# A change to a kernel

A Trainium2 kernel in raw Bass. Each change is traced through the code before it is run; then its result is given, and at the end why.

## The inputs

From the reference program:

~~~python
D_MODEL = 1024
BATCH = 1
SEQ = 512
DEPTH = 2
CHUNK = 64
N_A = max(1, DEPTH // 2)
N_B = DEPTH - N_A
GDN_HEADS = 8
GDN_HEAD_DIM = 128
GDN_WIDTH = GDN_HEADS * GDN_HEAD_DIM
CONV_WIDTH = 4
SB_HEADS = 16
SB_HEAD_DIM = 64
SB_WIDTH = SB_HEADS * SB_HEAD_DIM
Q_BLOCK = 128
EPS = 1e-6
DEPTH_2 = 1
HEAD_DIM = 64
MIX_WIDTH = D_MODEL
FOURIER_WIDTH = MIX_WIDTH // 2
ATTN_WIDTH = MIX_WIDTH - FOURIER_WIDTH
N_FOURIER_GROUPS = FOURIER_WIDTH // HEAD_DIM
N_SLOTS = ATTN_WIDTH // HEAD_DIM
DILATED_CONFIGS = ((128, 1), (512, 4), (2048, 16))
N_CFG = len(DILATED_CONFIGS)
N_ATTN_HEADS = N_SLOTS * N_CFG
QKV_WIDTH = N_ATTN_HEADS * HEAD_DIM
IN_WIDTH = 2 * FOURIER_WIDTH + 3 * QKV_WIDTH + ATTN_WIDTH
SPLIT_POINTS = tuple(int(p) for p in np.cumsum([FOURIER_WIDTH, FOURIER_WIDTH, QKV_WIDTH, QKV_WIDTH, QKV_WIDTH]))
NORM_EPS = 1e-6
MASK_VALUE = -1e30
_drawn_inputs = setup_inputs
def setup_inputs(seed=0):
    out = dict(first_inputs(seed))
    for name, value in second_inputs(seed + 1).items():
        if name != "x":
            out[name + "_2"] = value
    return out
def setup_inputs(seed=0):
    import zlib
    import numpy as np
    out = dict(_drawn_inputs(seed))
    spreads = {}
    factors = {'norm_g': 7.386,
     'b_ada': 2.792,
     'o_gain_a': 8.0,
     'kv_norm_g': 8.0,
     'b_ada_kv': 8.0,
     'k_gain': 8.0,
     'q_gain_b': 8.0,
     'norm_w_2': 6.51,
     'q_norm_w_2': 8.0,
     'k_norm_w_2': 8.0}
    for name, (base, spread) in spreads.items():
        noise = np.random.default_rng([zlib.crc32(name.encode()), seed]).standard_normal(out[name].shape)
        drawn = base * np.exp(spread * noise) if base else spread * noise
        out[name] = __import__('jax').numpy.asarray(drawn.astype(out[name].dtype))
    for name, factor in factors.items():
        out[name] = (out[name] * factor).astype(out[name].dtype)
    return out
~~~

## The kernel

This version passes the check below. Parts that the changes do not touch are left out, as marked.

~~~python
from contextlib import ExitStack
import numpy as np
import concourse.bass as bass
from concourse import mybir
F32 = mybir.dt.float32
F32R = mybir.dt.float32r
BF16 = mybir.dt.bfloat16
I32 = mybir.dt.int32
ALU = mybir.AluOpType
ACT = mybir.ActivationFunctionType
LN_EXP = "natural_log_exp_and_others"
T, D = 512, 1024
KD = D // 128
NT = T // 128
HG, CH = 8, 64
# ... lines 16 to 28 left out
def constants():
    p = np.arange(128)[:, None]
    c = np.arange(128)[None, :]
    same = (p // CH) == (c // CH)
# ... lines 33 to 45 left out
    for n, b in enumerate(LEVELS):
        even = np.arange(CH)[(np.arange(CH) // b) % 2 == 0][None, :]
# ... lines 48 to 78 left out
def mixer_stack(nc, x, c, norm_g, w_ada, b_ada, w_in_a, conv_w_a, a_log_a, dt_bias_a, o_gain_a, w_out_a,
# ... lines 80 to 82 left out
    with ctx:
        def sb(name, shape, dt=F32, scope=None):
            return (scope or ctx).enter_context(nc.sbuf_tensor(name, shape, dt))
        def sem(name):
            return ctx.enter_context(nc.semaphore(name))
# ... lines 88 to 99 left out
        gt = sb("gt", [128, 16, 32])
# ... lines 101 to 103 left out
        def C(name):
            return cs[:, _C[name][0]:_C[name][1]]
        ident, ones, onesbd, tri = C("ident"), C("ones"), C("onesbd"), C("tri")
        epsc = C("eps")
        with ExitStack() as scope:
# ... lines 109 to 126 left out
            Sst = sb("Sst", [128, HG, 128], F32, scan_scope)
            Sgl = sb("Sgl", [128, HG, 128], F32, scan_scope)
            vnew = sb("vnew", [128, HG // 2, 128], F32, scan_scope)
            osb = sb("osb", [128, HG, 128], F32, scan_scope)
            scan_scope.close()
        with ExitStack() as scope:
            egt = sb("egt", [128, 2, 512], F32, scope)
# ... lines 134 to 141 stand in the diff
            with ExitStack() as s2:
                ada_a = sb("ada_a", [128, 4, 2048], F32, s2)
            with ExitStack() as s2:
                hA_hi = sb("hA_hi", [128, KD, T], F32R, s2)
                hA_lo = sb("hA_lo", [128, KD, T], F32R, s2)
            with ExitStack() as s2:
                xa = sb("xa", [128, HG, NT, 2, CH], F32, s2)
# ... lines 149 to 152 left out
            qkvT = sb("qkvT", [128, 24, T], F32, A)
# ... lines 154 to 164 left out
            V = sb("V", [128, NT, HG, 128], F32, A)
# ... lines 166 to 223 left out
        ps = ctx.enter_context(nc.psum_tensor("ps", [128, 8, 512], F32))
        dense = [ps[:, b, :] for b in range(4)]
        XT, attnT = xa[:, :, :, 0, :], xa[:, :, :, 1, :]
# ... lines 227 to 278 left out
        (cst_loaded, rows_loaded, small_loaded, cols_full, cols_ready, cact_ready, xt_full_act, xt_act,
         ada_done, mods_ready, sq_ready, sq_used, ss_read, r_ready, u_ready, hhi_ready, hlo_ready, wba_split,
         ba_full) = (sem(n) for n in (
# ... lines 282 to 284 left out
        ada_loaded = [sem(f"ada_loaded{u}") for u in range(2 * EARLY)]
        raw_loaded = [sem(f"raw_loaded{s}") for s in range(2)]
        hi_ready, lo_ready, half_done, dense_full = (sem(n) for n in ("hi_ready", "lo_ready", "half_done", "dense_full"))
        conv_step, conv_done, silu_done, zs_done, qkn_done = (sem(n) for n in (
            "conv_step", "conv_done", "silu_done", "zs_done", "qkn_done"))
        gate_dve, gate_act, gate_pe, gz_done = (sem(n) for n in ("gate_dve", "gate_act", "gate_pe", "gz_done"))
        (v_tp, v_evac, k_tp, k_evac, g_bc, kkqk, eg_t, dm_done, dec_done, qd_done, attn_done, nt_done, xt1_done, xin_done,
         x_evac, yi_init, y_full, yi_done, xn_full, w_full, w_evac) = (sem(n) for n in (
             "v_tp", "v_evac", "k_tp", "k_evac", "g_bc", "kkqk", "eg_t", "dm_done", "dec_done", "qd_done", "attn_done",
             "nt_done", "xt1_done", "xin_done", "x_evac", "yi_init", "y_full", "yi_done", "xn_full", "w_full", "w_evac"))
        (vn_full, vn_done, su_full, sg_done, s_done, o_full, o_evac, oss_done, or_done, y_done, y_tp, yhi_done,
         ylo_done) = (sem(n) for n in (
             "vn_full", "vn_done", "su_full", "sg_done", "s_done", "o_full", "o_evac", "oss_done", "or_done", "y_done",
             "y_tp", "yhi_done", "ylo_done"))
        res_done, kq_done, kqn_done, v_done, gate_done = (sem(n) for n in (
            "res_done", "kq_done", "kqn_done", "v_done", "gate_done"))
        (qk_full, abs_done, e_done, l_done, nlk_done, after_step, after_done, sfx_full, wt_done, pv_full, yb_done, ybhi_done,
         yblo_done) = (sem(n) for n in (
             "qk_full", "abs_done", "e_done", "l_done", "nlk_done", "after_step", "after_done", "sfx_full", "wt_done", "pv_full",
             "yb_done", "ybhi_done", "yblo_done"))
        (fc_loaded, wf_full, wbd_done, pf_full, pf_done, f_full, yf_done, va_zero, sco_full,
         sco_done, exp_done, pt_full, pt_done, wv_full, n_done, st_full, st_done, mixw_act, mixw_dve, pk_full, mixp_done,
         mixhi_done, mixlo_done, out2_done, stored) = (sem(n) for n in (
             "fc_loaded", "wf_full", "wbd_done", "pf_full", "pf_done", "f_full", "yf_done", "va_zero", "sco_full", "sco_done", "exp_done", "pt_full", "pt_done", "wv_full", "n_done", "st_full",
             "st_done", "mixw_act", "mixw_dve", "pk_full", "mixp_done", "mixhi_done", "mixlo_done", "out2_done", "stored"))
        bf_ready, mixt_done, row_done, mod_full = (sem(n) for n in ("bf_ready", "mixt_done", "row_done", "mod_full"))
# ... lines 311 to 317 stand in the diff
        picks_ready = sem("picks_ready")
        cz_done = sem("cz_done")
        sfx_first, abs_first = sem("sfx_first"), sem("abs_first")
        swapped = [sem(f"swapped{s}") for s in range(2)]
        v_moved = [sem(f"v_moved{s}") for s in range(2)]
        bias_loaded = [sem(f"bias_loaded{s}") for s in range(2)]
# ... lines 324 to 328 left out
        def heads(ap):
            return ap.rearrange("p (i h) -> p i h", h=HG)
        def shares():
            return gt[:, 7:9, :].rearrange("p a b -> p (a b)")
        def out_bank(b, t):
            return ps[:, t if b == 0 else (4, 6, 0, 1)[t], :]
        def tiles64(ap):
# ... lines 336 to 341 stand in the diff
        def side(n):
            return slice(64 * n, 64 * n + 64)
        def step_beta(ap):
            return ap.rearrange("p (i c k) -> p i c k", i=NT, c=2)
        def v_bank(h):
            return 1 if h == 1 else 4
        def k_bank(h):
            return 2 if h == 1 else 5
# ... lines 350 to 352 left out
        def att(n, at=0, end=1280):
            return att_a[:, n % 5, at:end] if n % 5 < 3 else att_b[:, n % 5 - 3, at:end]
        def logits(n, j, at=0):
# ... lines 356 to 360 left out
        def even(ap, b):
            return ap.rearrange("p i (n two b) -> p i n two b", two=2, b=b)[:, :, :, 0, :]
        def odd(ap, b):
            return ap.rearrange("p i (n two b) -> p i n two b", two=2, b=b)[:, :, :, 1, :]
# ... lines 365 to 439 left out
        def _(pool):
# ... lines 441 to 450 left out
                                       ALU.subtract).then_inc(lo_ready, 1)
            for d in (D_Z, D_Z + 1):
# ... lines 453 to 460 stand in the diff
            pool.wait_ge(cz_done, 1)
# ... lines 462 to 469 stand in the diff
                    if p:
                        pool.wait_ge(attn_done, h - 1)
                    pool.tensor_tensor(dec[:, s, :, :], C("decmask").unsqueeze(1).broadcast_to([128, NT, CH]),
                                       heads(gt[:, 7, :])[:, :, h].unsqueeze(2).broadcast_to([128, NT, CH]),
                                       ALU.subtract).then_inc(mc_done, 1)
            def decayed_queries(p):
                for s in range(2):
                    h = 2 * p + s
                    pool.wait_ge(eg_t, h + 1)
                    pool.wait_ge(kkqk, h + 1)
# ... lines 480 to 491 stand in the diff
            decayed_queries(0)
# ... lines 493 to 498 stand in the diff
                    restores(p + 1, (0, 1))
            pool.wait_ge(zs_done, 8)
            pool.wait_ge(small_loaded, 64)
            for t in range(NT):
                z = zs[:, t, :].rearrange("p (h n) -> p h n", h=HG)
                pool.tensor_tensor(z, z, ogain[:, :].unsqueeze(1).broadcast_to([128, HG, 128]),
                                   ALU.mult).then_inc(gz_done, 1)
            pool.wait_ge(gate_act, 9)
            for j in range(1, 2 * NT):
                if j < 2 * NT - 1:
                    for g in range(2):
# ... lines 510 to 512 left out
                        pool.tensor_tensor(Sgl[:, hs, :], Sst[:, hs, :], decay.unsqueeze(2).broadcast_to([128, 4, 128]),
                                           ALU.mult).then_inc(sg_done, 1)
                if j >= 3 and j % 2:
                    i = (j - 3) // 2
                    for g in range(2):
                        hs = slice(4 * g, 4 * g + 4)
                        pool.wait_ge(os_done, 2 * i + g + 1)
                        pool.tensor_tensor(osb[:, hs, :], osb[:, hs, :],
                                           zs[:, i, 512 * g:512 * g + 512].rearrange("p (h n) -> p h n", h=4),
                                           ALU.mult).then_inc(y_done, 1)
# ... lines 523 to 525 left out
            for d in range(D_OUTB, len(blocks)):
                if d == D_OUT2 + 1:
# ... lines 528 to 532 left out
                    for grp, sums in ((0, qA), (1, qB)):
                        for hp in range(4):
# ... lines 535 to 538 left out
                            if grp:
                                pool.tensor_tensor(sums[:, hp, :].rearrange("p (r a) -> p r a", r=NCLS),
                                                   sums[:, hp, :].rearrange("p (r a) -> p r a", r=NCLS),
                                                   g.rearrange("p (a r) -> p r a", r=NCLS),
                                                   ALU.mult).then_inc(gated_sums, 1)
                            else:
                                pool.tensor_tensor(sums[:, hp, :], sums[:, hp, :], g, ALU.mult).then_inc(gated_sums, 1)
# ... lines 546 to 553 left out
        def _(act):
# ... lines 555 to 577 left out
            def split_hi(d, s):
# ... lines 579 to 581 left out
                A(whi[:, s, :], raw[:, s, :], ACT.Copy).then_inc(hi_ready, 1)
# ... lines 583 to 605 left out
            def root_pair(g, summed):
                act.wait_ge(sq_used, summed)
                r_used(g - 1)
                first, second = rbuf[:, g % 2, :], rbuf[:, (g + 1) % 2, :]
                A(first, ssbank(g), ACT.Ln, scale=1.0 / 64, bias=epsc).then_inc(ss_read, 1)
# ... lines 611 to 616 left out
            def root_halves(g, summed):
# ... lines 618 to 620 left out
                first, second = rbuf[:, g % 2, :], rbuf[:, (g + 1) % 2, :]
# ... lines 622 to 629 left out
            def norm_hi(n, dst, shift):
                act.wait_ge(u_ready, n + 1)
                if shift is None:
                    A(dst, tmpu[:, n % 2, :], ACT.Copy).then_inc(hhi_ready, 1)
# ... lines 634 to 637 left out
            for i in range(NT):
                act.wait_ge(xt_full_act, i + 1)
                A(x_part(i, 0), x_bank(i, 0), ACT.Copy).then_inc(xt_act, 1)
# ... lines 641 to 652 left out
            A(wba_hi[:, :, :], wba[:, :, :], ACT.Copy).then_inc(wba_split, 1)
# ... lines 654 to 658 left out
            def qkv_block(i):
                for s in range(2):
                    act.wait_ge(raw_loaded[s], (i + (load_of["dense", 0] + 2)) * 16)
                    act.wait_ge(dense_full, i * 4 + (2 * s + 2))
                    A(whi[:, s, :], raw[:, s, :], ACT.Copy).then_inc(hi_ready, 1)
# ... lines 664 to 718 left out
            def head_rows(h):
                act.wait_ge(v_tp, h + 1)
                A(V[:, :, h, :], ps[:, v_bank(h), :].rearrange("p (i n) -> p i n", i=4), ACT.Copy).then_inc(v_evac, 1)
                act.wait_ge(k_evac, h + 1)
# ... lines 723 to 725 left out
                k.then_inc(kd_evac, 1)
# ... lines 727 to 729 left out
                if h < HG // 2:
                    last = A(egt[:, h % 2, :], ps[:, g_bank(h), :], ACT.Exp)
                else:
                    for c in range(2):
                        last = A(egt[:, h % 2, :].rearrange("p (i c n) -> p i c n", c=2, n=CH)[:, :, c, :],
                                 ps[:, g_bank(h), :].rearrange("p (i c n) -> p i c n", c=2, n=CH)[:, :, 1 - c, :], ACT.Exp)
                last.then_inc(eg_t, 1)
# ... lines 737 to 754 stand in the diff
                        elif lv == 1:
                            head_rows(2 * p + 3)
# ... lines 757 to 767 stand in the diff
            def o_rows(i, g):
                n = 2 * i + g
                act.wait_ge(o_full, n + 1)
                if i:
                    act.wait_ge(y_tp, n - 1)
                A(osb[:, 4 * g:4 * g + 4, :], ps[:, 4 + g, :].rearrange("p (h n) -> p h n", h=4),
                  ACT.Copy).then_inc(o_evac, 1)
# ... lines 775 to 799 left out
            def y_hi(i, g):
                act.wait_ge(y_tp, 2 * i + g + 1)
                A(yA_hi[:, 4 * g:4 * g + 4, 128 * i:128 * i + 128],
                  ps[:, 6 + g, :].rearrange("p (h n) -> p h n", h=4), ACT.Copy).then_inc(yhi_done, 1)
            act.wait_ge(w_full, HG)
# ... lines 805 to 863 left out
            for j in range(4):
                act.wait_ge(dense_full, 4 * D_VB + j + 1)
                A(Vb[:, j, 0:512], dense[j], ACT.Copy).then_inc(v_done, 1)
# ... lines 867 to 1041 left out
        def _(dve):
            STT, TT, copy = dve.scalar_tensor_tensor, dve.tensor_tensor, dve.tensor_copy
# ... lines 1044 to 1062 left out
            def early_mods(p):
# ... lines 1064 to 1072 left out
                STT(amul[:, 0, 2 * p:2 * p + 2], mods[:, 8 + 2 * p:10 + 2 * p], 1.0, cols1[:, 8 + 2 * p:10 + 2 * p],
                    ALU.add, ALU.mult).then_inc(mods_pair, 1)
            def low_parts(p):
                dve.wait_ge(mods_pair, 2 * p + 2)
                for k in (2 * p, 2 * p + 1):
# ... lines 1078 to 1080 left out
                    dve.tensor_scalar(tmpu[:, k % 2, :], xr[:, k, :], amul[:, 0, k:k + 1], mods[:, k:k + 1],
                                      ALU.mult, ALU.add).then_inc(u_ready, 1)
                    dve.wait_ge(u_ready, k + 1)
                    dve.wait_ge(hhi_ready, k + 1)
                    TT(hA_lo[:, k, :], tmpu[:, k % 2, :], hA_hi[:, k, :].bitcast(F32), ALU.subtract).then_inc(hlo_ready, 1)
# ... lines 1086 to 1091 left out
            TT(wba_lo[:, :, :], wba[:, :, :], wba_hi[:, :, :].bitcast(F32), ALU.subtract).then_inc(wba_split, 1)
# ... lines 1093 to 1096 left out
            def norm(n0, r, mul, shift, hi, lo):
                def low(k):
                    dve.wait_ge(hhi_ready, n0 + k + 1)
                    dve.wait_ge(u_ready, n0 + k + 1)
                    if shift is None:
                        TT(lo[:, k, :], tmpu[:, k % 2, :], hi[:, k, :].bitcast(F32), ALU.subtract).then_inc(hlo_ready, 1)
# ... lines 1103 to 1105 left out
                for k in range(KD):
                    if n0 + k >= 2:
                        dve.wait_ge(hlo_ready, n0 + k - 1)
                    STT(tmpu[:, k % 2, :], xT[:, k, :], mul[:, k:k + 1], r,
                        ALU.mult, ALU.mult).then_inc(u_ready, 1)
# ... lines 1111 to 1113 left out
            def conv_tile(i, j):
# ... lines 1115 to 1118 left out
                dve.tensor_scalar(y, src, tap(3), None, ALU.mult).then_inc(conv_step, 1)
                for n in (1, 2):
                    dve.wait_ge(conv_step, i * 12 + (3 * j + n))
                    STT(y[:, n:], src[:, 0:T - n], tap(3 - n), y[:, n:], ALU.mult, ALU.add).then_inc(conv_step, 1)
                dve.wait_ge(conv_step, i * 12 + (3 * j + 3))
                STT(y[:, 3:], src[:, 0:T - 3], tap(0), y[:, 3:], ALU.mult, ALU.add).then_inc(conv_done, 1)
# ... lines 1125 to 1133 left out
            def lengths(t0, t1):
                for t in range(t0, t1):
                    dve.wait_ge(r_ready, G_GDN + t + 1)
                    STT(qkvT[:, t, :], qkvT[:, t, :], 128.0 ** -0.5 if t < HG else 1.0, rbuf[:, (G_GDN + t) % 2, :],
                        ALU.mult, ALU.mult).then_inc(qkn_done, 1)
# ... lines 1139 to 1155 left out
            STT(heads(gt[:, 5, :]), heads(gt[:, 15, :]), -1.0, gt[:, 14, 0:8].unsqueeze(1).broadcast_to([128, NT, HG]),
                ALU.mult, ALU.mult).then_inc(gate_dve, 1)
# ... lines 1158 to 1161 left out
            dve.tensor_scalar(gt[:, 9, :], gt[:, 6, :], -1.0, None, ALU.mult).then_inc(gate_dve, 1)
# ... lines 1163 to 1166 left out
            m.then_inc(beta_done, 1)
# ... lines 1168 to 1171 left out
            TT(gt[:, 8, :], baps[:, 96:128], gt[:, 7, :], ALU.subtract).then_inc(gate_dve, 1)
            copy(gt[:, 12, :], baps[:, 128:160]).then_inc(gate_dve, 1)
            copy(gt[:, 13, :], baps[:, 160:192]).then_inc(gate_dve, 1)
            lengths(8, 16)
            def keys_scaled(h):
# ... lines 1177 to 1185 stand in the diff
                for c in range(2):
                    rs = slice(64 * c, 64 * c + 64)
                    m = TT(dec[rs, h % 2, :, :],
                           ps[rs, g_bank(h), :].rearrange("p (i c n) -> p i c n", c=2, n=CH)[:, :, c, :],
                           dec[rs, h % 2, :, :], ALU.add)
                m.then_inc(dm_done, 1)
            def first_inverse(h):
                dve.wait_ge(dec_done, h + 1)
# ... lines 1194 to 1212 stand in the diff
            for h in range(2):
                decay_exponents(h)
            for h in range(2):
                first_inverse(h)
                scores_decayed(h)
# ... lines 1218 to 1230 stand in the diff
                        elif lv == 1:
                            decay_exponents(2 * p + 2)
                            keys_scaled(2 * p + 3)
                        elif lv == 2:
                            decay_exponents(2 * p + 3)
                            first_inverse(2 * p + 2)
                        elif lv == 3:
# ... lines 1238 to 1247 left out
            STT(amul[:, 1, :], mods[:, 56:64], 1.0, cols1[:, 88:96], ALU.add, ALU.mult).then_inc(mods_ready, 1)
            STT(amul[:, 2, :], mods[:, 32:40], 1.0, cols1[:, 16:24], ALU.add, ALU.mult).then_inc(mods_ready, 1)
# ... lines 1250 to 1265 left out
            dve.wait_ge(w_evac, HG)
            dve.wait_ge(beta_done, 1)
            for j in range(2 * NT):
                i, c = divmod(j, 2)
                dve.wait_ge(vn_full, j + 1)
                TT(vnew[:, :, :], ps[:, c, :].rearrange("p (h n) -> p h n", h=4),
                   step_beta(gt[:, 2, :])[:, i, c, :].unsqueeze(2).broadcast_to([128, 4, 128]),
                   ALU.mult).then_inc(vn_done, 1)
                if j < 2 * NT - 1:
                    for g in range(2):
# ... lines 1276 to 1280 left out
                        else:
                            dve.wait_ge(sg_done, 2 * (j - 1) + g + 1)
                            TT(Sst[:, hs, :], su, Sgl[:, hs, :], ALU.add).then_inc(s_done, 1)
# ... lines 1284 to 1291 left out
            def residual(d, n, gate):
                for j in range(4):
                    m = (n + j) % 8
                    dve.wait_ge(dense_full, 4 * d + j + 1)
                    STT(xT[:, m, :], dense[j], mods[:, gate + m:gate + m + 1], xT[:, m, :],
                        ALU.mult, ALU.add).then_inc(res_done, 1)
# ... lines 1298 to 1314 left out
            def gained(g, n, dst, gain):
                for j in range(4):
                    dve.wait_ge(r_ready, g + j + 1)
                    dve.wait_ge(kq_done, n + j + 1)
                    STT(dst(j), dst(j), gain(j), rbuf[:, (g + j) % 2, :], ALU.mult, ALU.mult).then_inc(kqn_done, 1)
# ... lines 1320 to 1328 left out
            def yb(kt):
# ... lines 1330 to 1334 left out
                TT(ybt[:, kt % 2, :], ps[:, 6 + kt % 2, :], zsT[:, kt, :], ALU.mult).then_inc(yb_done, 1)
            def yb_low(kt):
                dve.wait_ge(ybhi_done, kt + 1)
                dve.wait_ge(yb_done, kt + 1)
                TT(yB_lo[:, kt, :], ybt[:, kt % 2, :], yB_hi[:, kt, :].bitcast(F32), ALU.subtract).then_inc(yblo_done, 1)
# ... lines 1340 to 1511 left out
        def _(pe):
# ... lines 1513 to 1753 left out
            for n, m in enumerate((tri, onesbd, C("half0"), C("half1"))):
# ... lines 1755 to 1757 left out
            TILES = [(i, c) for i in range(NT) for c in range(2)]
            def block64(bank, s, i, c):
                return ps[64 * c:64 * c + 64, bank, 256 * s + CH * i:256 * s + CH * i + CH]
            fill = [(a, s) for a in range(4, 16) for s in range(2)]
# ... lines 1762 to 1770 stand in the diff
                        last = mm(ps[side(n), bank, 128 * i:128 * i + 128],
                                  qkvT[:, t, 128 * i + 64 - 64 * n:128 * i + 128 - 64 * n], ident, start=True, stop=True)
                return last
            def head_turned(h):
                if h == 0:
                    pe.wait_ge(ss_read, G_B)
                elif h == 1:
                    pe.wait_ge(zs_done, 7)
                elif h % 2:
                    pe.wait_ge(v_evac, h)
                elif h == 2:
                    pe.wait_ge(nt_done, 2)
# ... lines 1783 to 1789 stand in the diff
                        pe.wait_ge(k_evac, h)
# ... lines 1791 to 1797 stand in the diff
                elif h == 1:
                    pe.wait_ge(zs_done, 8)
                else:
                    pe.wait_ge(eg_t, h)
                    pe.wait_ge(dm_done, h)
                    if h >= 4:
                        pe.wait_ge(w_evac, h - 2 - h % 2)
                for i in range(NT):
                    last = mm(ps[:, g_bank(h), 128 * i:128 * i + 128],
                              gt[:, 5, 8 * i + h:8 * i + h + 1].broadcast_to([128, 128]), tri, start=True, stop=True)
                last.then_inc(g_bc, 1)
            def keys_keys(h):
                if h % 2 == 0:
                    pe.wait_ge(v_evac, 1 if h == 0 else h + 2)
                for i, c in TILES:
                    ts = slice(128 * i + 64 * c, 128 * i + 64 * c + 64)
                    mm(block64(4, h % 2, i, half_of(h, c)), qkvT[:, 8 + h, ts], qkvT[:, 8 + h, ts], start=True, stop=True)
            def keys_queries(h):
                if h % 2 == 0:
                    pe.wait_ge(k_evac, h + 2)
                    pe.wait_ge(kd_evac, h + 2)
                for i, c in TILES:
                    ts = slice(128 * i + 64 * c, 128 * i + 64 * c + 64)
                    last = mm(block64(5, h % 2, i, half_of(h, c)), qkvT[:, 8 + h, ts], qkvT[:, h, ts], start=True, stop=True)
                last.then_inc(kkqk, 1)
            for h in range(2):
                head_turned(h)
                head_gates(h)
            for h in range(2):
                keys_keys(h)
            for h in range(2):
                keys_queries(h)
            filler()
# ... lines 1831 to 1888 stand in the diff
                        pe.wait_ge(w_evac, 2 * p)
                    for i, c in TILES:
                        rs = slice(64 * c, 64 * c + 64)
                        last = mm(ps[:, W_BANKS[s][c], CH * i:CH * i + CH],
                                  kbg[rs, h % 4, i, :], XT[rs, h, i, :], start=True, stop=True)
                    last.then_inc(w_full, 1)
# ... lines 1895 to 1901 stand in the diff
            pe.wait_ge(mods_ready, 1)
            def y_transposes(i, g):
# ... lines 1904 to 1907 left out
                for k in range(4):
                    last = pe.transpose(ps[:, 6 + g, 128 * k:128 * k + 128], osb[:, 4 * g + k, :], ident if g else C("swap"))
                last.then_inc(y_tp, 1)
            def chunk_values(i, c):
# ... lines 1912 to 1918 stand in the diff
                i, c = divmod(j, 2)
                cs128 = slice(128 * i + 64 * c, 128 * i + 64 * c + 64)
                rs = [side(half_of(4 * g, c)) for g in range(2)]
                other = [side(1 - half_of(4 * g, c)) for g in range(2)]
# ... lines 1923 to 2013 left out
            def qk(n):
                s, kt = n % 2, n // 2
                rs, other = slice(64 * s, 64 * s + 64), slice(64 - 64 * s, 128 - 64 * s)
# ... lines 2017 to 2047 left out
            def weighted(kt):
# ... lines 2049 to 2051 left out
                for j in range(NT):
                    for n in (2 * kt, 2 * kt + 1):
                        rs = slice(64 * (n % 2), 64 * (n % 2) + 64)
# ... lines 2055 to 2103 left out
            def window(grp, beside):
                pe.wait_ge(kqn_done, 24 + 16 * grp)
                def scores(n):
                    hp, t = divmod(n, 4)
                    ts = slice(128 * t, 128 * t + 128)
                    for e in range(2):
                        rs, bank = slice(64 * e, 64 * e + 64), ps[:, 4 + e, :]
# ... lines 2111 to 2292 left out
~~~

## The check

Each version is built for the chip and then run in the instruction-level simulator with its race detector on. The run must end, and the outputs must be finite and agree with the reference within bounds. A version can fail by a data race, a semaphore race, a deadlock, NaN or inf, wrong values, a read of memory that it has not written, or a refusal by the build. The simulator fills memory that was never written with NaN and refuses most reads of bytes that still belong to an earlier tile.

## Change 1, to the kernel above

~~~diff
--- before.py
+++ after.py
@@ -134,8 +134,9 @@
             dec = sb("dec", [128, 2, 4, CH], F32, scope)
             ntm = sb("ntm", [128, 4, 4, CH], F32, scope)
             xin = sb("xin", [128, 4, 4, CH], F32, scope)
-            yib = sb("yib", [128, 2, 2, 4, CH], F32, scope)
+            yib = sb("yib", [128, 2, 8, CH], F32, scope)
             kbg = sb("kbg", [128, 4, 4, 128], F32, scope)
+            x0 = sb("x0", [128, 4, 4, CH], F32, scope)
         hold = sb("hold", [128, 12288])
         assert hold is not None
         with ExitStack() as A:
@@ -311,7 +312,7 @@
         bat_done, rb_kept, kd_evac, xt_init = (sem(n) for n in ("bat_done", "rb_kept", "kd_evac", "xt_init"))
         gated_sums, sta_full, sta_done, yf_step = (sem(n) for n in ("gated_sums", "sta_full", "sta_done", "yf_step"))
         os_done, mc_done, rh_read = sem("os_done"), sem("mc_done"), sem("rh_read")
-        beta_done = sem("beta_done")
+        beta_done, xt_moved = sem("beta_done"), sem("xt_moved")
         x_tile = [sem(f"x_tile{i}") for i in range(NT)]
         xt_full_dve, xt_dve, rowsq_done, xr_done, mods_pair = (sem(n) for n in (
             "xt_full_dve", "xt_dve", "rowsq_done", "xr_done", "mods_pair"))
@@ -336,6 +337,10 @@
             return ap[:, 0:256].rearrange("p (i n) -> p i n", i=NT)
         def half_bank(bank, s):
             return ps[:, bank, 256 * s:256 * s + 256].rearrange("p (i n) -> p i n", i=NT)
+        def both(bank):
+            return ps[:, bank, :].rearrange("p (i n) -> p i n", i=2 * NT)
+        def of_pair(ap, h):
+            return ap[:, h:h + 2, :, :].rearrange("p h i n -> p (h i) n")
         W_BANKS = ((6, 1), (3, 2))
         def half_of(h, c):
             return c if h < HG // 2 else 1 - c
@@ -453,8 +458,9 @@
                 for s in range(2):
                     split_lo(d, s)
             identb = C("id64").unsqueeze(1).broadcast_to([128, NT, CH])
-            def restore(p, lv, s):
-                pool.tensor_copy(yib[:, s, (p + lv) % 2, :, :], identb).then_inc(yi_init, 1)
+            def restore(p, lv):
+                pool.tensor_copy(yib[:, (p + lv) % 2, :, :],
+                                 C("id64").unsqueeze(1).broadcast_to([128, 2 * NT, CH])).then_inc(yi_init, 1)
             pool.wait_ge(cst_loaded, 16)
             pool.wait_ge(hlo_ready, KD)
             pool.memset(cactz[:, :, :], 0.0).then_inc(cz_done, 1)
@@ -462,8 +468,8 @@
             pool.wait_ge(cact_ready, 1)
             pool.tensor_copy(cactz[:, :, 23:24], cact[:, :].unsqueeze(2)).then_inc(cz_done, 1)
             pool.wait_ge(dense_full, 4 * D_OUTA)
-            for h in range(HG):
-                pool.tensor_copy(XT[:, h, :, :], identb).then_inc(xt_init, 1)
+            for h in range(4):
+                pool.tensor_copy(x0[:, h, :, :], identb).then_inc(xt_init, 1)
             def masked_sums(p):
                 for s in range(2):
                     h = 2 * p + s
@@ -480,12 +486,11 @@
                     pool.tensor_tensor(qkvT[:, h, :], qkvT[:, h, :], egt[:, s, :], ALU.mult).then_inc(qd_done, 1)
             def restores(p, levels):
                 for lv in levels:
-                    for s in range(2):
-                        if lv >= 2:
-                            pool.wait_ge(xn_full, 10 * p + 2 * (lv - 2) + s + 1)
-                        elif p:
-                            pool.wait_ge(xn_full, 10 * (p - 1) + 2 * (lv + 3) + s + 1)
-                        restore(p, lv, s)
+                    if lv >= 2:
+                        pool.wait_ge(xn_full, 5 * p + lv - 1)
+                    elif p:
+                        pool.wait_ge(xn_full, 5 * (p - 1) + lv + 4)
+                    restore(p, lv)
             pool.wait_ge(gate_dve, 8)
             masked_sums(0)
             restores(0, (0, 1))
@@ -493,6 +498,11 @@
             for p in range(HG // 2):
                 if p < HG // 2 - 1:
                     masked_sums(p + 1)
+                if p < 2:
+                    for h in (2 * p, 2 * p + 1):
+                        pool.wait_ge(xin_done, h + 1)
+                        pool.wait_ge(xt_moved, h + 1)
+                        pool.tensor_copy(x0[:, h, :, :], identb).then_inc(xt_init, 1)
                 restores(p, (2, 3, 4))
                 if p < HG // 2 - 1:
                     decayed_queries(p + 1)
@@ -737,18 +747,23 @@
             def head_decays(h):
                 act.wait_ge(dm_done, h + 1)
                 A(dec[:, h % 2, :, :], dec[:, h % 2, :, :], ACT.Exp).then_inc(dec_done, 1)
+            def inverse_moved(h):
+                act.wait_ge(xt1_done, h + 1)
+                for n in range(2):
+                    last = A(XT[side(1 - n), h, :, :], x0[side(n), h % 4, :, :], ACT.Copy)
+                last.then_inc(xt_moved, 1)
             head_rows(0)
             head_rows(1)
-            head_decays(0)
-            head_decays(1)
+            for h in range(2):
+                head_decays(h)
+            for h in range(2):
+                inverse_moved(h)
             for p in range(HG // 2):
                 for lv, b in enumerate(LEVELS):
-                    for s in range(2):
-                        h = 2 * p + s
-                        act.wait_ge(xn_full, 10 * p + 2 * lv + s + 1)
-                        if lv < 4:
-                            A(even(xin[:, h % 4, :, :], b), even(half_bank(1 + s, 0), b), ACT.Copy).then_inc(x_evac, 1)
-                        A(odd(XT[:, h, :, :], b), odd(half_bank(1 + s, 1), b), ACT.Copy).then_inc(x_evac, 1)
+                    act.wait_ge(xn_full, 5 * p + lv + 1)
+                    if lv < 4:
+                        A(even(of_pair(xin, 2 * p % 4), b), even(both(1), b), ACT.Copy).then_inc(x_evac, 1)
+                    A(odd(of_pair(XT, 2 * p), b), odd(both(2), b), ACT.Copy).then_inc(x_evac, 1)
                     if p < HG // 2 - 1:
                         if lv == 0:
                             head_rows(2 * p + 2)
@@ -757,11 +772,13 @@
                             head_decays(2 * p + 2)
                         elif lv == 2:
                             head_decays(2 * p + 3)
+                        else:
+                            inverse_moved(2 * p + lv - 1)
                 for s in range(2):
                     h = 2 * p + s
                     act.wait_ge(w_full, h + 1)
                     for n, bank in enumerate(W_BANKS[s]):
-                        last = A(qkvT[:, 8 + h, :].rearrange("p (i c n) -> p i c n", c=2, n=CH)[:, :, half_of(h, n), :],
+                        last = A(qkvT[:, 8 + h, :].rearrange("p (i c n) -> p i c n", c=2, n=CH)[:, :, half_of(h, 1 - n), :],
                                  half_bank(bank, 0), ACT.Copy, scale=-1.0)
                     last.then_inc(w_evac, 1)
             junk, oss = arow, nmx
@@ -1177,9 +1194,10 @@
                 dve.wait_ge(k_tp, h + 1)
                 if h >= 4:
                     dve.wait_ge(w_full, h - 3)
-                TT(kbg[:, h % 4, :, :], ps[:, k_bank(h), :].rearrange("p (i n) -> p i n", i=NT),
-                   heads(gt[:, 10, :])[:, :, h].unsqueeze(2).broadcast_to([128, NT, 128]),
-                   ALU.mult).then_inc(k_evac, 1)
+                for n in range(2):
+                    m = TT(kbg[side(1 - n), h % 4, :, :], ps[side(n), k_bank(h), :].rearrange("p (i n) -> p i n", i=NT),
+                           heads(gt[side(n), 10, :])[:, :, h].unsqueeze(2).broadcast_to([64, NT, 128]), ALU.mult)
+                m.then_inc(k_evac, 1)
             def decay_exponents(h):
                 dve.wait_ge(eg_t, h + 1)
                 dve.wait_ge(mc_done, h + 1)
@@ -1194,19 +1212,19 @@
                 dve.wait_ge(kkqk, h + 2 - h % 2)
                 dve.wait_ge(gate_dve, 7)
                 if h >= 4:
-                    dve.wait_ge(y_full, 10 * (h // 2 - 1))
+                    dve.wait_ge(y_full, 5 * (h // 2 - 1))
                 for i in range(NT):
                     m = STT(ntm[:, h % 4, i, :], half_bank(4, h % 2)[:, i, :],
                             gt[:, 9, 8 * i + h:8 * i + h + 1], dec[:, h % 2, i, :], ALU.mult, ALU.mult)
                 m.then_inc(nt_done, 1)
                 dve.wait_ge(nt_done, h + 1)
                 dve.wait_ge(xt_init, h + 1)
-                dve.copy_predicated(XT[:, h, :, :], C("m1t").bitcast(I32).unsqueeze(1).broadcast_to([128, NT, CH]),
+                dve.copy_predicated(x0[:, h % 4, :, :], C("m1t").bitcast(I32).unsqueeze(1).broadcast_to([128, NT, CH]),
                                     ntm[:, h % 4, :, :]).then_inc(xt1_done, 1)
             def scores_decayed(h):
                 TT(attnT[:, h, :, :], half_bank(5, h % 2), dec[:, h % 2, :, :], ALU.mult).then_inc(attn_done, 1)
                 dve.wait_ge(xt1_done, h + 1)
-                dve.transpose(xin[:, h % 4, :, :], XT[:, h, :, :]).then_inc(xin_done, 1)
+                dve.transpose(xin[:, h % 4, :, :], x0[:, h % 4, :, :]).then_inc(xin_done, 1)
             dve.wait_ge(gate_act, 9)
             for h in range(2):
                 keys_scaled(h)
@@ -1218,13 +1236,11 @@
             for p in range(HG // 2):
                 for lv, b in enumerate(LEVELS):
                     mask = C("lev")[:, 32 * lv:32 * lv + 32].bitcast(I32).rearrange("p (n b) -> p n b", b=b)
-                    for s in range(2):
-                        dve.wait_ge(y_full, 10 * p + 2 * lv + 2)
-                        dve.wait_ge(yi_init, 10 * p + 2 * lv + s + 1)
-                        dve.copy_predicated(
-                            even(yib[:, s, (p + lv) % 2, :, :], b),
-                            mask.unsqueeze(1).broadcast_to([128, NT, 32 // b, b]),
-                            even(half_bank(0, s), b)).then_inc(yi_done, 1)
+                    dve.wait_ge(y_full, 5 * p + lv + 1)
+                    dve.wait_ge(yi_init, 5 * p + lv + 1)
+                    dve.copy_predicated(even(yib[:, (p + lv) % 2, :, :], b),
+                                        mask.unsqueeze(1).broadcast_to([128, 2 * NT, 32 // b, b]),
+                                        even(both(0), b)).then_inc(yi_done, 1)
                     if p < HG // 2 - 1:
                         if lv == 0:
                             keys_scaled(2 * p + 2)
@@ -1762,9 +1778,9 @@
             def filler():
                 if fill:
                     late_unit(*fill.pop(0))
-            def tokens_down(bank, t, h):
+            def tokens_down(bank, t, exchanged):
                 for i in range(NT):
-                    if h < HG // 2:
+                    if not exchanged:
                         last = pe.transpose(ps[:, bank, 128 * i:128 * i + 128], qkvT[:, t, 128 * i:128 * i + 128], ident)
                         continue
                     for n in range(2):
@@ -1783,7 +1799,7 @@
                     pe.wait_ge(v_evac, 1)
                 else:
                     pe.wait_ge(nt_done, h)
-                tokens_down(v_bank(h), 16 + h, h).then_inc(v_tp, 1)
+                tokens_down(v_bank(h), 16 + h, h < HG // 2).then_inc(v_tp, 1)
                 pe.wait_ge(qkn_done, HG + h + 1)
                 if h >= 2:
                     if h % 2:
@@ -1791,7 +1807,7 @@
                         pe.wait_ge(kd_evac, h)
                     else:
                         pe.wait_ge(attn_done, h)
-                tokens_down(k_bank(h), 8 + h, h).then_inc(k_tp, 1)
+                tokens_down(k_bank(h), 8 + h, h >= HG // 2).then_inc(k_tp, 1)
             def head_gates(h):
                 if h == 0:
                     pe.wait_ge(zs_done, 5)
@@ -1831,58 +1847,51 @@
             for p in range(HG // 2):
                 nxt = 2 * p + 2 if p < HG // 2 - 1 else None
                 for lv, b in enumerate(LEVELS):
+                    if lv == 0:
+                        if p == 0:
+                            pe.wait_ge(eg_t, 1)
+                            pe.wait_ge(dm_done, 1)
+                        pe.wait_ge(xin_done, 2 * p + 2)
+                    else:
+                        pe.wait_ge(x_evac, 9 * p + 2 * lv - 1)
                     for s in range(2):
-                        h = 2 * p + s
-                        if lv == 0:
-                            if h == 0:
-                                pe.wait_ge(eg_t, 1)
-                                pe.wait_ge(dm_done, 1)
-                            pe.wait_ge(xin_done, h + 1)
+                        for i, n in TILES:
+                            last = mm(block64(0, s, i, 1 - n), ntm[side(n), (2 * p + s) % 4, i, :],
+                                      xin[side(n), (2 * p + s) % 4, i, :], start=True, stop=True)
+                    last.then_inc(y_full, 1)
+                    if nxt is not None and lv < 2:
+                        head_turned(nxt + lv)
+                        head_gates(nxt + lv)
+                    elif nxt is not None and lv == 2:
+                        for h in (nxt, nxt + 1):
+                            keys_keys(h)
+                        for h in (nxt, nxt + 1):
+                            keys_queries(h)
+                    else:
+                        filler()
+                    pe.wait_ge(yi_done, 5 * p + lv + 1)
+                    if lv == 0:
+                        pe.wait_ge(xt_moved, 2 * p + 2)
+                        if p:
+                            pe.wait_ge(w_evac, 2 * p)
                         else:
-                            pe.wait_ge(x_evac, 18 * p + 4 * (lv - 1) + 2 * s + 1)
-                        for i, c in TILES:
-                            rs = slice(64 * c, 64 * c + 64)
-                            last = mm(block64(0, s, i, c), ntm[rs, h % 4, i, :], xin[rs, h % 4, i, :],
-                                      start=True, stop=True)
-                        last.then_inc(y_full, 1)
-                    if nxt is not None:
-                        if lv < 2:
-                            head_turned(nxt + lv)
-                        elif lv == 2:
-                            keys_keys(nxt)
-                            keys_keys(nxt + 1)
-                    filler()
-                    if nxt is not None:
-                        if lv < 2:
-                            head_gates(nxt + lv)
-                        elif lv == 2:
-                            keys_queries(nxt)
-                            keys_queries(nxt + 1)
+                            pe.wait_ge(v_evac, 2)
+                            pe.wait_ge(kd_evac, 2)
+                    else:
+                        pe.wait_ge(x_evac, 9 * p + 2 * lv)
                     for s in range(2):
-                        h = 2 * p + s
-                        n = 10 * p + 2 * lv + s + 1
-                        pe.wait_ge(yi_done, n)
-                        if lv == 0:
-                            pe.wait_ge(xt1_done, h + 1)
-                            if p:
-                                pe.wait_ge(w_evac, 2 * p)
-                            else:
-                                pe.wait_ge(v_evac, 2)
-                                pe.wait_ge(kd_evac, 2)
-                        else:
-                            pe.wait_ge(x_evac, 18 * p + 4 * (lv - 1) + 2 * s + 2)
-                        for i, c in TILES:
-                            rs = slice(64 * c, 64 * c + 64)
+                        for i, n in TILES:
+                            xt, yi = XT[side(n), 2 * p + s, i, :], yib[side(n), (p + lv) % 2, 4 * s + i, :]
                             if lv < 4:
-                                mm(block64(1 + s, 0, i, c), XT[rs, h, i, :], yib[rs, s, (p + lv) % 2, i, :],
-                                   start=True, stop=True)
-                            last = mm(block64(1 + s, 1, i, c), yib[rs, s, (p + lv) % 2, i, :], XT[rs, h, i, :],
-                                      start=True, stop=True)
-                        last.then_inc(xn_full, 1)
+                                mm(block64(1, s, i, 1 - n), xt, yi, start=True, stop=True)
+                            last = mm(block64(2, s, i, n), yi, xt, start=True, stop=True)
+                    last.then_inc(xn_full, 1)
+                    if nxt is not None and lv < 3:
+                        filler()
                 filler()
                 for s in range(2):
                     h = 2 * p + s
-                    pe.wait_ge(x_evac, 18 * p + 16 + s + 1)
+                    pe.wait_ge(x_evac, 9 * p + 9)
                     if h == 0:
                         pe.wait_ge(gate_dve, 11)
                     elif s == 0:
@@ -1895,7 +1904,7 @@
             while fill:
                 filler()
             late_columns()
-            pe.wait_ge(x_evac, 18 * (HG // 2))
+            pe.wait_ge(x_evac, 9 * (HG // 2))
             pe.wait_ge(w_evac, HG)
             pe.wait_ge(qd_done, HG)
             pe.wait_ge(attn_done, HG)
@@ -1912,7 +1921,7 @@
                 for k in range(4):
                     for n in range(2):
                         h = k if n == c else 4 + k
-                        last = mm(ps[side(n), c, 128 * k:128 * k + 128], XT[side(n), h, i, :], V[side(n), i, h, :],
+                        last = mm(ps[side(n), c, 128 * k:128 * k + 128], XT[side(1 - n), h, i, :], V[side(1 - n), i, h, :],
                                   start=k == 0, stop=i == 0 and c == 0, skip_group_check=True)
                 return last
             for j in range(2 * NT):
~~~

### Trace

1. Hunks in order.
- Allocation: `yib` becomes `[128, 2, 8, CH]`; new `x0` `[128, 4, 4, CH]`.
- Semaphore `xt_moved`; views `both` and `of_pair`.
- Pool: `restore` covers both heads; `xt_init` fills four `x0` slots, then four more; `xn_full` counts change.
- ACT: `inverse_moved` copies `x0` to `XT` across sides; evacuation is per pair; W evacuation uses `half_of(h, 1 - n)`.
- DVE: `kbg` is written across sides; `first_inverse` and `scores_decayed` use `x0`; one masked copy per level.
- PE: `tokens_down` takes a flag; level loop, banks 0, 1, 2, filler places and counts change; `chunk_values` reads `side(1 - n)`.

2. Space and views. `yib` stays 2·8·64·4 = 4096 bytes. The scope holds `egt` 4096, `dec` 2048, `ntm` 4096, `xin` 4096, `yib` 4096, `kbg` 8192 and `x0` 4096, 30720 bytes in all. It closes before `hold` reserves 12288·4 = 49152, so the total does not grow. `of_pair(XT, h)`: in `xa` the head step is 512 elements and the tile step 128, and 512 = 4·128, so `(h i)` merges. For `xin` the steps are 256 and 64, which merge too. `both(bank)` puts head s, tile i at 256s + 64i, as `block64` writes it. `even` leaves partition plus three dims, as before.

3. Do the sides agree? `x0` and `xin` are native. Y: operands on `side(n)`, output in `block64(0, s, i, 1 - n)`, so `yib` side 1−n holds native block n. `inverse_moved` writes `XT[side(1 - n)]` from `x0[side(n)]`: the same crossing. In the X step, `XT[side(n)]` and `yib[side(n)]` both hold block 1−n. Bank 1 output goes to side 1−n, native again for `xin`; bank 2 output goes to side n, crossed as `XT` needs. Every level repeats this.

4. Do the outside users follow? `kbg[side(1 - n)]` comes from native PSUM and native `gt[side(n), 10]`, so it is crossed like `XT`. The W bank for c now holds native side 1−c, and the evacuation names `half_of(h, 1 - n)`. V is turned with `exchanged = h < HG // 2`, so heads 0 to 3 have chunk m on side 1−m and heads 4 to 7 on side m. `chunk_values` for n = c takes head k < 4 on side 1−n: V chunk n = c and XT native side n. For n = 1−c, head 4+k on side 1−n gives chunk 1−n = c in V, and XT native side n, which for late heads is chunk 1−n. Both outputs stay on side n, as `vnew` and `step_beta` expect. The decayed key in `head_rows` still reads the native k bank.

5. Are the crossed operands legal? The crossing matmuls of the level loop have row tile 64n and column tile 64(1−n). The Trainium skill, TensorE page, takes the row from the operands' start and the column from the output's start; 0 and 64 are both allowed. In bank 0 the two row tiles write different quadrants, and likewise in banks 1 and 2. The crossing `TT` has one PSUM input and one SBUF input, on one quadrant, with the output at another start; the VectorE page restricts two SBUF inputs, not this output. The ACT copies start at 0 or 64.

6. Counts. `x_evac` gives nine per pair: level L's xin copy is 9p+2L+1, its XT copy 9p+2L+2, level 4's lone copy 9p+9. PE at p=0, lv=1 waits for 1 before Y and 2 before X; at lv=4 for 7 and 8; at p=3, lv=4 for 34 and 35; W waits for 36. These match. `y_full`, `yi_init`, `yi_done` and `xn_full` are 5p+lv+1.

7. `yib` slots. Slot `(p+lv)%2`: at p=0, lv=2 Pool waits `xn_full` 1, the last reader of slot 0. At p=1, lv=0 slot 1 was last read at p=0, lv=3, count 4, and the line gives 5·0+0+4 = 4. For lv=1 it gives 5, level 4. Closed.

8. PSUM reuse. Bank 0 at the next level: PE has already waited `yi_done` of this level. Bank 1 waits both evacuations through `9 * p + 2 * lv`. At lv=0, p=0, `v_evac` 2 and `kd_evac` 2 free the turned banks 1 and 2; `head_rows` waits `k_evac` before `kd_evac`, so DVE's read of bank 2 is covered. Later pairs wait `w_evac` 2p for W's banks 1 and 2.

9. `x0` reuse. Slot 0 is filled at `xt_init` 1, masked by DVE (`xt1_done`), read by the transpose (`xin_done`) and by ACT (`xt_moved`). Pool waits both at h+1 before refilling; count 5 then serves head 4. At p=1 heads 2 and 3 refill slots 2 and 3 as counts 7 and 8. `xt_moved` rises on ACT in head order, so `2 * p + 2` proves both heads.

10. Can this cycle? ACT calls `inverse_moved(2)` at p=0, lv=3, needing `xt1_done` 3. DVE calls `first_inverse(2)` at lv=2, needing `kkqk` 4, which PE issues at lv=2 before waiting `yi_done` 3. PE's keys need `v_evac` 4 and `kd_evac` 4 from ACT's lv=1 `head_rows(3)`, which follows `xn_full` 2. `head_gates(3)` at lv=1 needs `dm_done` 3; DVE's lv=1 `decay_exponents(2)` needs `eg_t` 3 from ACT's lv=0. Pool's p=1 refill needs `xt_moved` 4 from ACT's p=0, lv=4, which waits only `xn_full` 5; restores for p=0 precede it. No cycle. For h=4, `y_full` 5 protects the `ntm` and `xin` slots, since one increment follows both heads' matmuls.

11. Filler: with a next pair, levels 0 to 2 run it after X and levels 3, 4 in the `else`; without one, every level does, plus one at the end. That is six per pair, as before. Its banks and waits are in left-out lines.

12. Does `x0` share bytes with an earlier scope? The first scope and this one start at the same base, and `x0` takes bytes 26624 to 30720 beyond it. Pool writes it after `dense_full` 4·D_OUTA, before `gate_dve` 8. The other tenant is in left-out lines 109 to 126. Of the printed scan buffers, `Sst` and `vnew` are written by DVE after `w_evac` HG, `Sgl` follows `s_done` and `osb` follows `o_full`; all come after the last `x0` read. An early tenant remains unseen.

13. `XT` writes move from Pool to ACT. ACT waits `xt1_done`, which follows `xt_init`, which follows `dense_full` 4·D_OUTA; the old guard for the region's former tenant survives.

14. Weighing: layout, counts, slots and banks agree at every printed place. The riskiest new access is `x0`, refilled by Pool while ACT and DVE read it; `pool.wait_ge(xin_done, h + 1)` and `pool.wait_ge(xt_moved, h + 1)` close that. What remains is the unseen first-scope tenant, where a race would be the way to fail. The forecast is a pass.

Verdict before the run: it passes the check (chance of passing: 75 in 100).

### Result

The version passed the check. It also gave the right result on a Trainium2 chip.

## Why change 1 passed

A near version failed with a data race:

~~~text
PsumBankConflict: PSUM bank conflict (core 0): PE WRITE(ps) and the earlier PE WRITE(ps) both use PSUM bank 1, partitions 0-31, and nothing orders them: the earlier instruction is PE instruction #1048 and engine PE is only synchronized with PE instructions through #1030. PSUM collision: two Tensor Engine matmuls from different row tiles (stationary operands at SBUF partitions 0 and 64, tiling mode 64x64) write the same PSUM bank quadrant (partitions 0-63 and 0-63) without ordering. The PE array runs different row tiles of one tiling mode concurrently; on trn2 this is NRT error 1004 (PSUM_COLLISION) at 4 or more fp32 columns per matmul and silently wrong sums at 1-2 columns.
[cut]
~~~

From that version to this one (the hunks that bear on the fault; 10 others are left out):

~~~diff
--- before.py
+++ after.py
@@ -757,12 +761,8 @@
             for p in range(HG // 2):
                 for lv, b in enumerate(LEVELS):
+                    act.wait_ge(xn_full, 5 * p + lv + 1)
                     if lv < 4:
-                        for s in range(2):
-                            act.wait_ge(xn_full, 10 * p + 2 * lv + s + 1)
-                            A(even(xin[:, (2 * p + s) % 4, :, :], b), even(half_bank(1 + s, 0), b),
-                              ACT.Copy).then_inc(x_evac, 1)
-                    for s in range(2):
-                        act.wait_ge(xn_full, 10 * p + 2 * lv + s + 1)
-                        A(odd(XT[:, 2 * p + s, :, :], b), odd(half_bank(1 + s, 1), b), ACT.Copy).then_inc(x_evac, 1)
+                        A(even(of_pair(xin, 2 * p % 4), b), even(both(1), b), ACT.Copy).then_inc(x_evac, 1)
+                    A(odd(of_pair(XT, 2 * p), b), odd(both(2), b), ACT.Copy).then_inc(x_evac, 1)
                     if p < HG // 2 - 1:
                         if lv == 0:
@@ -1882,16 +1879,12 @@
                             pe.wait_ge(kd_evac, 2)
                     else:
-                        pe.wait_ge(x_evac, 18 * p + 4 * (lv - 1) + 4)
-                    ends = [None, None]
-                    for i in range(NT):
-                        for first in range(2):
-                            for s in range(2):
-                                h, n = 2 * p + s, s ^ first
-                                xt, yi = XT[side(n), h, i, :], yib[side(n), s, (p + lv) % 2, i, :]
-                                if lv < 4:
-                                    mm(block64(1 + s, 0, i, 1 - n), xt, yi, start=True, stop=True)
-                                ends[s] = mm(block64(1 + s, 1, i, n), yi, xt, start=True, stop=True)
-                    for last in ends:
-                        last.then_inc(xn_full, 1)
+                        pe.wait_ge(x_evac, 9 * p + 2 * lv)
+                    for s in range(2):
+                        for i, n in TILES:
+                            xt, yi = XT[side(n), 2 * p + s, i, :], yib[side(n), (p + lv) % 2, 4 * s + i, :]
+                            if lv < 4:
+                                mm(block64(1, s, i, 1 - n), xt, yi, start=True, stop=True)
+                            last = mm(block64(2, s, i, n), yi, xt, start=True, stop=True)
+                    last.then_inc(xn_full, 1)
                     if nxt is not None and lv < 3:
                         filler()
~~~

The risky place is the crossing matmuls. In the new X step one product lands on `side(1 - n)` and the other on `side(n)`, while the stationary operand starts at 64·n.

The rule, in the message and on the Trainium skill's PSUM page, is that two row tiles must not write one bank × quadrant at the same time.

The near version put both products in one bank: `block64(1 + s, 0, i, 1 - n)` and `block64(1 + s, 1, i, n)`. For s = 0 that is bank 1. Partitions 0–63 took the first product from the row tile at 64 and the second from the row tile at 0, with no wait inside the loop. The message names bank 1, those partitions and stationary starts 0 and 64. Likely pair: these two lines at s = 0, since the message gives no source line.

The passing version splits by product: `block64(1, s, i, 1 - n)` and `block64(2, s, i, n)`. In bank 1, side 0 comes only from row tile 64 and side 1 only from row tile 0; in bank 2 each side comes from its own row tile. The two heads share the banks by columns.

ACT follows with `even(both(1), b)` and `odd(both(2), b)`, and `pe.wait_ge(x_evac, 9 * p + 2 * lv)` guards reuse at the next level.

The trace in hindsight. The forecast was right. Step 5 decided it: "the two row tiles write different quadrants, and likewise in banks 1 and 2" is the property the near version lacked. Step 14 nevertheless ranked the `x0` refill as the riskiest access.

Step 10 is false where it says ACT's p=0, lv=4 "waits only xn_full 5": `inverse_moved(3)` also has `act.wait_ge(xt1_done, h + 1)`, that is `xt1_done` 4. That increment comes from `first_inverse(3)`, whose call is not printed. The run ended, so no deadlock arose there.

Step 12 rested on left-out lines, for the early tenant of the `x0` bytes and for "`Sgl` follows `s_done`". The simulator's race detector reported neither.

To carry over. When a change makes 64-row matmuls write the opposite partition half, list for each PSUM bank and quadrant which row tiles write it between waits; where direct and crossed products from different row tiles of one tiling mode would write the same bank quadrant, they need separate banks or an ordering between them.
